# A change to a kernel

A Trainium2 kernel in raw Bass. Each change is traced through the code before it is run; then its result is given, and at the end why.

## The inputs

From the reference program:

~~~python
D_MODEL = 1024
BATCH = 1
SEQ = 256
DEPTH = 1
N_MIXERS = 2
ATT_HEADS = 8
ATT_HEAD_DIM = D_MODEL // ATT_HEADS
MOBA_BLOCK = 256
MOBA_TOPK = 3
MOBA_QUERY_CHUNK = 32
MLSTM_HEADS = 8
MLSTM_DV = D_MODEL // MLSTM_HEADS
MLSTM_DQK = MLSTM_DV // 2
MLSTM_CHUNK = 64
GATE_SOFTCAP = 15.0
D_FF = 4 * D_MODEL
RMS_EPS = 1e-6
N_ATTN_LAYERS = (DEPTH + N_MIXERS - 1) // N_MIXERS
N_MLSTM_LAYERS = DEPTH // N_MIXERS
DEPTH_2 = 2
CHUNK = 64
Q_BLOCK = 128
HEAD_DIM = 64
CONV_WIDTH = D_MODEL // 2
LRU_WIDTH = D_MODEL // 2
CONV_GROUPS = CONV_WIDTH // HEAD_DIM
LRU_HEADS = LRU_WIDTH // HEAD_DIM
SHORT_CONV_K = 3
LRU_CONV_K = 4
RG_C = 8.0
SB_HEADS = D_MODEL // HEAD_DIM
D_FF_2 = ((8 * D_MODEL // 3 + 255) // 256) * 256
N_MOD = 6
EPS = 1e-6
_drawn_inputs = setup_inputs
def setup_inputs(seed=0):
    out = dict(first_inputs(seed))
    for name, value in second_inputs(seed + 1).items():
        if name != "x":
            out[name + "_2"] = value
    return out
def setup_inputs(seed=0):
    import zlib
    import numpy as np
    out = dict(_drawn_inputs(seed))
    spreads = {}
    factors = {'l0_ada_b_2': 2.716,
     'l0_mix_norm_2': 8.0,
     'l0_conv_b_b_2': 64.0,
     'l0_rg_a_w_2': 3.487,
     'l0_rg_a_b_2': 64.0,
     'l0_rg_x_b_2': 64.0,
     'l0_ffn_norm_2': 64.0,
     'l1_ada_b_2': 4.141,
     'l1_mix_norm_2': 64.0,
     'l1_q_norm_2': 64.0,
     'l1_k_norm_2': 64.0,
     'l1_ffn_norm_2': 64.0,
     'l1_w_qkv_2': 2.669,
     'l1_w_out_2': 2.672}
    for name, (base, spread) in spreads.items():
        noise = np.random.default_rng([zlib.crc32(name.encode()), seed]).standard_normal(out[name].shape)
        drawn = base * np.exp(spread * noise) if base else spread * noise
        out[name] = __import__('jax').numpy.asarray(drawn.astype(out[name].dtype))
    for name, factor in factors.items():
        out[name] = (out[name] * factor).astype(out[name].dtype)
    return out
~~~

## The kernel

This version passes the check below. Parts that the changes do not touch are left out, as marked.

~~~python
from contextlib import ExitStack
import concourse.bass as bass
from concourse import mybir
F32 = mybir.dt.float32
F32R = mybir.dt.float32r
ALU = mybir.AluOpType
ACT = mybir.ActivationFunctionType
AX = mybir.AxisListType
P = 128
TOK = 256
NT = TOK // P
D = 1024
KB = D // P
CH = 512
HALF = 256
UNIT = 2048
# ... lines 17 to 23 left out
SB_DH = D // SB_HEADS
# ... lines 25 to 33 left out
U_QKV1 = 0
# ... lines 35 to 43 left out
R_CONV_A, R_CONV_B, R_CONV_BIAS, R_RG_A, R_RG_X, R_LAMBDA, N_ROWS = 0, 3, 7, 8, 9, 10, 11
# ... lines 45 to 66 left out
def block_program(nc, a, out):
    ctx = ExitStack()
    with ctx:
# ... lines 70 to 73 left out
        def sem(name):
            return ctx.enter_context(nc.semaphore(name))
# ... lines 76 to 84 left out
        aT_hi, aT_lo = aT[:, 0, :, :], aT[:, 1, :, :]
        hT_hi = sb("hT_hi", [P, 4, TOK], F32R)
        hT_lo = sb("hT_lo", [P, 4, TOK], F32R)
        gain = sb("gain", [P, 4, D])
# ... lines 89 to 91 left out
        ones = sb("ones", [P, P])
# ... lines 93 to 98 left out
        sums = sb("sums", [P, 2])
        half_sums = sb("half_sums", [P, 4])
        var = sb("var", [P, 2])
        log_var = sb("log_var", [P, 2])
        rstd = sb("rstd", [P, 2])
        ones_r = sb("ones_r", [P, P], F32R)
        half = sb("half", [P, 1])
        eps = sb("eps", [P, 1])
# ... lines 107 to 148 left out
        acc = ps("acc", [P, 4, CH])
# ... lines 150 to 176 left out
        apart = {2 * u + 1: tuple(flat(part) for part in pair) for u, pair in (
# ... lines 178 to 181 left out
            (U_WOUT1 + 2, (aT_hi[:, 0:4, :], aT_lo[:, 0:4, :])))}
# ... lines 183 to 186 left out
        def rounded_part(v):
            return apart[v][0] if v in apart else w_hi[:, slot_of(v), :]
        def rest_part(v):
# ... lines 190 to 193 left out
        def blocks_in(banks):
            return banks.rearrange("p a (b n) -> p a b n", n=TOK)
        def blocks_of(banks):
            return banks.rearrange("p a (b n) -> p b a n", n=TOK)
        NORMS_T = 3, 5
        def norm_banks(k, t):
            if k in NORMS_T:
                return [acc[:, 2 * t, :], acc[:, 2 * t + 1, :]]
            if k == 1:
                return [acc[:, 0, :], acc[:, 1, :]]
            if k == 2:
                return [tp[:, 0, :], tp[:, 1, :]]
            return [ub[:, 0, :], ub[:, 1, :]] if t else [tp[:, 0, :], tp[:, 1, :]]
        x_loaded = [sem("x_loaded0"), sem("x_loaded1")]
        rows_loaded = sem("rows_loaded")
        small_loaded = sem("small_loaded")
        gain_spread = sem("gain_spread")
        gain_loaded = [sem(f"gain_loaded{n}") for n in range(8)]
        w_loaded = [sem(f"w_loaded{n}") for n in range(SLOTS)]
        hi_done = sem("hi_done")
        lo_done = sem("lo_done")
        w_used = sem("w_used")
# ... lines 216 to 229 left out
        consts = sem("consts")
# ... lines 231 to 237 left out
        sq_done = sem("sq_done")
        sq_half = sem("sq_half")
# ... lines 240 to 242 left out
        rstd_done = sem("rstd_done")
        xn_done = sem("xn_done")
        nT_done = sem("nT_done")
        n_hi = sem("n_hi")
        n_lo = sem("n_lo")
# ... lines 248 to 319 left out
        gains = [a["norm_mix_pre"][0], a["norm_mix_post"][0], a["norm_ffn_pre"][0], a["norm_ffn_post"][0],
# ... lines 321 to 328 left out
        def hi_count(v, i=None, per=0):
            return plus(v + 1, i, 2 * per)
        block = ctx.enter_context(nc.Block())
        @block.sync
        def _(sp):
            def load_part(v, n, src, i, per):
                if v >= SLOTS:
                    sp.wait_ge(lo_done, plus(v - SLOTS + 1, i, 2 * per))
                dst = w_raw[:, v % SLOTS, :].rearrange("p (k n) -> p k n", n=n)
                sp.dma_start(dst, src).then_inc(w_loaded[v % SLOTS], 16)
# ... lines 339 to 347 left out
            def down(u, w, row_block, i=None, per=0):
                for q in range(2):
                    load_part(2 * u + q, D, w[:, bass.ds(row_block + q, 1), :], i, per)
# ... lines 351 to 359 left out
            def load_ada(slot, rb, cols_of, before=None, i=None, per=0):
                if before is not None:
                    sp.wait_ge(ada_used, plus(before, i, per))
                layer, third = cols_of
                src = ada_w[layer][:, bass.ds(rb, 1), third * UNIT:(third + 1) * UNIT]
                sp.dma_start(ada_slot[slot].unsqueeze(1), src).then_inc(ada_loaded[slot], 16)
            def load_mix(n):
                if n >= 6:
                    sp.wait_ge(mix_used, n - 5)
                sp.dma_start(mix_slot[n % 6], ada_w[0][:, n // 2, n % 2 * D:(n % 2 + 1) * D]).then_inc(mix_loaded[n % 6], 16)
# ... lines 370 to 379 stand in the diff
            proj_T_half(U_QKV1 + 3, qkv1, QKV_CHUNKS[1] * CH + HALF)
            vectors = [(rows[R_CONV_A:R_CONV_A + 3, :], a["l0_conv_a_w_2"]),
                       (rows[R_CONV_B:R_CONV_B + 4, :], a["l0_conv_b_w_2"]),
                       (rows[R_CONV_BIAS:R_CONV_BIAS + 1, :], a["l0_conv_b_b_2"].rearrange("(a n) -> a n", a=1)),
# ... lines 384 to 387 left out
            for dst, src in vectors:
                sp.dma_start(dst, src).then_inc(rows_loaded, 16)
# ... lines 390 to 393 left out
            sp.wait_ge(consts, 2)
            for g, name in enumerate(("l0_rg_a_w_2", "l0_rg_x_w_2")):
                for e in range(2):
                    q = slice(LRU_HEAD * e, LRU_HEAD * (e + 1))
                    small.append((rg_w[q, g, :, q], a[name].rearrange("(b e) i j -> e i b j", e=2)[e]))
            for c in range(2, 6):
                for h in range(2):
# ... lines 401 to 405 left out
                    if c == 2 and h == 0:
                        sp.wait_ge(nT_done, 4)
                    for n in ((0, 1), (2, 3), (4,), (5,), (6, 7), (8,), (9, 10), (11,))[2 * (c - 2) + h]:
                        load_mix(n)
                for dst, src in small[4 * (c - 2):4 * (c - 1)]:
                    sp.dma_start(dst, src).then_inc(small_loaded, 16)
# ... lines 412 to 419 left out
            sp.wait_ge(o_ready, HEADS)
            sp.wait_ge(mix_used, 16)
# ... lines 422 to 441 left out
            sp.wait_ge(xn_done, 8)
# ... lines 443 to 450 left out
            sp.wait_ge(x_ready, 4)
            load_gain(7)
            def swiglu(layer):
# ... lines 454 to 464 left out
                if layer == 0:
                    sp.wait_ge(x_ready, 6)
# ... lines 467 to 477 left out
            for n, (t, c) in enumerate(parts):
                sp.wait_ge(x_ready, 11 + n)
                sp.dma_start(out[0, t * P:(t + 1) * P, c], x[:, t, c]).then_inc(stored, 16)
            sp.wait_ge(stored, 16 * len(parts))
        @block.gpsimd
        def _(pool):
            n_chain = [0]
            def chained(ins):
                n_chain[0] += 1
                ins.then_inc(pool_chain, 1)
                pool.wait_ge(pool_chain, n_chain[0])
            def start_sums(layer, third, dst=None):
                c = slice(third * UNIT, (third + 1) * UNIT)
                dst = mod[:, c] if dst is None else dst
                chained(pool.memset(dst, 0.0))
                pool.dma_start(dst[0:1, :], ada_b[layer][:, c]).then_inc(ada_bias, 16)
            n_rstd = [0]
            def row_rstd(tiles=(0, 1)):
                for t in tiles:
                    n_rstd[0] += 1
                    pool.wait_ge(sq_done, n_rstd[0])
                    chained(pool.tensor_scalar(var[:, t:t + 1], sums[:, t:t + 1], 1.0 / D, EPS, ALU.mult, ALU.add))
                    pool.tensor_tensor(rstd[:, t:t + 1], var[:, t:t + 1], half[:, 0:1], ALU.pow).then_inc(rstd_done, 1)
            n_half = [0]
            def half_var(t, h):
                n_half[0] += 1
                n_rstd[0] += 1
                pool.wait_ge(sq_half, n_half[0])
                pool.tensor_scalar(var[:, t:t + 1], half_sums[:, 2 * t + h:2 * t + h + 1], EPS, None,
                                   ALU.add).then_inc(var_done, 1)
            pool.memset(eps[:, :], EPS)
            pool.memset(ones[:, :], 1.0).then_inc(consts, 1)
            chained(pool.memset(half[:, :], -0.5))
            chained(pool.memset(ident[:, :], 0.0))
# ... lines 512 to 518 stand in the diff
                              allow_small_or_imprecise_dtypes=True))
            chained(pool.memset(sb_mask[:, :], 0.0))
            pool.affine_select(out=sb_mask[:, :], in_=sb_mask[:, :], compare_op=ALU.is_ge, fill=NEG, base=-1,
                               pattern=[[-1, P]], channel_multiplier=1).then_inc(consts, 1)
            for lo, n, q0 in ((0, P, 0), (P, TOK, P)):
# ... lines 524 to 532 stand in the diff
            half_var(0, 0)
            half_var(1, 0)
            half_var(0, 0)
            half_var(1, 0)
            half_var(0, 0)
            half_var(0, 0)
            half_var(1, 1)
            half_var(1, 0)
# ... lines 541 to 546 left out
            chained(pool.memset(stick_new, 0.0))
# ... lines 548 to 551 left out
        def _(act):
            n_chain = [0]
            def chained(ins):
                n_chain[0] += 1
                ins.then_inc(act_chain, 1)
                act.wait_ge(act_chain, n_chain[0])
            def split_hi(u, i=None, per=0):
                if u >= U_END:
                    return
                for v in range(2 * u, 2 * u + 2):
                    split_part(v, i, per)
            def split_part(v, i=None, per=0):
                act.wait_ge(w_loaded[v % SLOTS], plus(16 * (v // SLOTS + 1), i, 16 * 2 * per // SLOTS))
                if v in before_in_slot:
                    act.wait_ge(w_used, before_in_slot[v] + 1)
                elif v >= SLOTS:
                    act.wait_ge(w_used, plus(v - SLOTS + 1, i, 2 * per))
                act.activation(rounded_part(v), w_raw[:, v % SLOTS, :], ACT.Copy).then_inc(hi_done, 1)
# ... lines 570 to 572 left out
            n_sq = [0]
            def row_square(t, src):
                n_sq[0] += 1
                act.activation(squares[:, t, :], src, ACT.Square, accum_out=sums[:, t:t + 1]).then_inc(sq_done, 1)
            def half_rstd(t, h, first):
                n_sq[0] += 1
                act.wait_ge(sq_done, n_sq[0])
                act.wait_ge(var_done, first)
                chained(act.activation(log_var[:, t:t + 1], half_sums[:, 2 * t + h:2 * t + h + 1], ACT.Ln,
                                       bias=var[:, t:t + 1]))
                act.activation(rstd[:, t:t + 1], log_var[:, t:t + 1], ACT.Exp, scale=-0.5).then_inc(rstd_done, 1)
            def half_square(t, h, src, done):
                act.activation(squares[:, t, h * CH:(h + 1) * CH], src, ACT.Square, scale=D ** -0.5,
                               accum_out=half_sums[:, 2 * t + h:2 * t + h + 1]).then_inc(done, 1)
            n_norm = [0]
            def norm(u, layer=None, parts=(0, 0, 0, 0)):
                k = n_norm[0]
                n_norm[0] += 1
                ada_parts(layer, parts[0], parts[1])
                for t in range(NT):
                    act.wait_ge(x_ready, 2 * (k - 1) + t + 1)
                    row_square(t, x[:, t, :])
                    if k == 4 or t == 1:
                        split_part(2 * u + 2 + t)
                    ada_parts(layer, parts[1 + t], parts[2 + t])
                    if t == 0:
                        norm_hi(k, 0)
# ... lines 600 to 607 stand in the diff
            def ada_parts(layer, n0, n1):
                for n in range(n0, n1):
                    c = ADA_ORDER[layer][n]
                    if layer and c == 10:
                        act.wait_ge(x_ready, 8)
# ... lines 613 to 615 left out
            def copy_chunk(u, bank, ct):
                act.wait_ge(w_used, parts_to(u + 2))
# ... lines 618 to 620 left out
            def copy_features(u, bank, dst, b):
                act.wait_ge(w_used, parts_to(u + 2))
                act.activation(dst[:, b:b + 3:2, :], bank.rearrange("p (b n) -> p b n", n=TOK), ACT.Copy).then_inc(cT_a, 1)
            def copy_T(dst, ct, b, scale=1.0):
                act.wait_ge(cT0, ct + 1)
                act.activation(dst[:, b:b + 2, :], chunk_banks(ct)[:, 0, :].rearrange("p (b n) -> p b n", n=TOK),
                               ACT.Copy, scale=scale).then_inc(cT_a, 1)
# ... lines 628 to 646 stand in the diff
                act.activation(dst[0], src, ACT.Copy).then_inc(ada_hi, 1)
            for step, n in ATT_STEPS:
                if step == "H":
                    split_hi(U_QKV1 + n)
                elif step == "X":
# ... lines 652 to 656 left out
                    chained(act.activation(lam[:, 0, :], cols[:, :, R_LAMBDA], ACT.Abs))
                    act.preload_act_table_set("natural_log_exp_and_others")
                    act.activation(lam[:, 1, :], lam[:, 0, :], ACT.Exp, scale=-1.0).then_inc(lam_exp, 1)
                elif step == "E" and n == 0:
                    copy_chunk(U_QKV1, acc[:, 0, :], T0["qkv1"])
                elif step == "E" and n < 4:
                    copy_features(U_QKV1 + 2 * n, acc[:, 2 * (n % 2), :], qkT, 4 * QKV_CHUNKS[n])
                elif step == "E":
                    copy_v(U_QKV1 + 2 * n, n - 4)
                elif step == "T":
                    copy_T(qkT, T0["qkv1"], 4 * QKV_CHUNKS[n])
                elif step == "A":
                    act.wait_ge(s_max, n + 1)
                    r = n % 4
                    for t, lo, w in ((0, 0, P), (1, P, TOK)):
                        act.activation(prob[:, r, lo:lo + w], prob[:, r, lo:lo + w], ACT.Exp, scale=DH ** -0.5,
                                       bias=att_nmax[:, r, t:t + 1], accum_out=att_sum[:, r, t:t + 1]).then_inc(s_exp, 1)
# ... lines 674 to 676 left out
                elif step == "V":
                    act.wait_ge(o_ready, n + 1)
                    act.activation(aT_hi[:, n, :], o_bank[n][:, 0:TOK], ACT.Copy).then_inc(o_hi, 1)
            def mlp_norm(u):
                n_norm[0] += 1
                act.wait_ge(tile0_first, 1)
# ... lines 683 to 699 stand in the diff
                act.wait_ge(x_half, 2)
# ... lines 701 to 707 stand in the diff
            def mlp_first(u):
                ada_parts(0, 2, 4)
                split_hi(u + 2)
                act.wait_ge(w_used, parts_to(u + 2))
                act.activation(gtok, tp[:, :, :], ACT.Relu).then_inc(act_h, 1)
                split_hi(u + 3)
# ... lines 714 to 716 left out
            def mlp_slice(u, j, i=None):
                split_hi(u + 2, i, 8)
                act.wait_ge(w_used, parts_to(u + 1, i, 8))
                act.wait_ge(h_ready, plus(j, i, 2))
                act.activation(gbuf[:, 0:2, :], ub[:, :, TOK:], ACT.Copy).then_inc(m_rest, 1)
                split_hi(u + 3, i, 8)
                act.wait_ge(w_used, parts_to(u + 2, i, 8))
                act.activation(gbuf[:, 2:4, :], tp[:, :, TOK:], ACT.Copy).then_inc(m_rest, 1)
                split_part(2 * u + 8, i, 8)
# ... lines 726 to 730 left out
                split_part(2 * u + 9, i, 8)
                act.wait_ge(h_ready, plus(j + 1, i, 2))
                if j == NJ_MLP - 1:
                    act.activation(last_h[0], hbuf, ACT.Copy).then_inc(hT_hi_done, 1)
                    split_hi(u + 5)
                    return
                split_hi(u + 5, i, 8)
                act.wait_ge(w_used, parts_to(u + 4, i, 8))
# ... lines 739 to 746 left out
            split_hi(U_WIN)
            def win_norm(u):
                n_norm[0] += 1
                act.wait_ge(half_done, 1)
# ... lines 751 to 767 stand in the diff
                act.wait_ge(x_half, 4)
# ... lines 769 to 775 stand in the diff
            win_norm(U_WIN)
            for step, n in LRU_STEPS:
                if step == "H":
                    split_hi(U_WIN + n)
# ... lines 780 to 794 left out
                elif step == "E" and n == 1:
                    act.wait_ge(w_used, parts_to(U_WIN + 4))
# ... lines 797 to 802 left out
                elif step == "E":
                    act.wait_ge(w_used, parts_to(U_WIN + 2 * n + 2))
                    b = 4 * WIN_CHUNKS[n]
                    banks = ub[:, :, :] if n == 4 else acc[:, 2 * (n % 2):2 * (n % 2) + 2, :]
                    act.activation(uT[:, b:b + 4, :].rearrange("p (b a) n -> p b a n", a=2), blocks_of(banks),
                                   ACT.Copy).then_inc(lru_u, 1)
                elif step == "J":
                    act.wait_ge(lru_p, 1)
                    for b in range(LB):
                        last = act.activation(conv_a[:, b, :], uT[:, 4 + b, :], ACT.Copy,
                                              scale=cols[:, b, R_CONV_A + 2:R_CONV_A + 3])
# ... lines 814 to 840 left out
                elif step == "Z" and n == 0:
                    act.wait_ge(lru_ya, 1)
                    act.activation(aT_hi[:, 0:LB, :], conv_a, ACT.Copy).then_inc(y_hi, 1)
            norm(U_SG0, 1, (0, 0, 2, 4))
            def swiglu(layer):
# ... lines 846 to 849 left out
                def first():
                    split_hi(u + 2)
                    act.wait_ge(w_used, parts_to(u + 2))
# ... lines 853 to 857 left out
                def one(v, j, i=None):
# ... lines 859 to 861 left out
                    act.wait_ge(w_used, parts_to(v + 1, i, 6))
# ... lines 863 to 869 left out
                    act.wait_ge(w_used, parts_to(v + 2, i, 6))
# ... lines 871 to 887 left out
            for step, n in STICK_STEPS:
                if step == "H":
                    split_part(2 * U_QKV2 + n)
                elif step == "Q":
                    act.wait_ge(w_used, parts_to(U_QKV2 + 2 * n + 2))
# ... lines 893 to 896 left out
                elif step == "N":
                    act.wait_ge(qk_ss_done, n + 1)
                    chained(act.activation(qk_rstd[:, :], qk_ss[:, :], ACT.Ln, scale=1.0 / SB_DH, bias=eps[:, 0:1]))
                    act.activation(qk_rstd[:, :], qk_rstd[:, :], ACT.Exp, scale=-0.5).then_inc(qk_rstd_done, 1)
# ... lines 901 to 906 left out
                elif step == "G":
# ... lines 908 to 911 left out
                    act.activation(stick_keep.rearrange("p (h n) -> p h n", h=2), z, ACT.Sigmoid,
                                   scale=-SB_DH ** -0.5).then_inc(z_keep, 1)
                    if n >= 2:
                        act.wait_ge(wT_ready, n - 1)
                    act.activation(stick_w[:, n % 2, :].rearrange("p (h n) -> p h n", h=2), z, ACT.Sigmoid,
                                   scale=SB_DH ** -0.5).then_inc(z_beta, 1)
# ... lines 918 to 924 left out
                elif step == "K":
                    act.wait_ge(ada_used, 40)
                    act.wait_ge(w_used, parts_to(U_WOUT1 + 2))
# ... lines 928 to 931 left out
        def _(dve):
            n_chain = [0]
            def chained(ins):
                n_chain[0] += 1
                ins.then_inc(dve_chain, 1)
                dve.wait_ge(dve_chain, n_chain[0])
            def split_lo(u, i=None, per=0):
                if u >= U_END:
                    return
                for v in range(2 * u, 2 * u + 2):
                    split_part(v, i, per)
            def split_part(v, i=None, per=0):
                dve.wait_ge(hi_done, hi_count(v, i, per))
                dve.tensor_tensor(rest_part(v), w_raw[:, v % SLOTS, :], rounded_part(v).bitcast(F32),
                                  ALU.subtract).then_inc(lo_done, 1)
# ... lines 947 to 951 left out
            n_norm, n_rstd = [0], [0]
            def norm_scale(t, g):
                chained(dve.tensor_tensor(xn[:, t, :], x[:, t, :], g, ALU.mult))
            def norm_rows(t, g, shift, out=0):
                n_rstd[0] += 1
                dve.wait_ge(rstd_done, n_rstd[0])
                src, op, by = (x[:, t, :], ALU.mult, g) if shift is None else (xn[:, t, :], ALU.add, shift)
                for g in range(2):
                    if out:
                        dve.wait_ge(ada_out, out + g + 1)
                    c = slice(g * CH, (g + 1) * CH)
                    dve.scalar_tensor_tensor(xn[:, t, c], src[:, c], rstd[:, t:t + 1], by[:, c], ALU.mult,
                                             op).then_inc(xn_done, 1)
            def norm_lo(t, q):
                k = n_norm[0]
                n_norm[0] += t * q
                dve.wait_ge(n_hi, 4 * k + 2 * t + q + 1)
                part = (slice(None), slice(4 * q, 4 * q + 4), slice(t * P, (t + 1) * P))
                bank_lo(aT_lo[part], aT_hi[part], norm_banks(k, t)[q].rearrange("p (b n) -> p b n", n=P)).then_inc(n_lo, 1)
            half = slice(0, CH), slice(CH, D)
# ... lines 972 to 974 left out
            def added(t, h):
                c = half[h]
                return dve.scalar_tensor_tensor(x[:, t, c], xn[:, t, c], rstd[:, t:t + 1], x[:, t, c], ALU.mult, ALU.add)
            def gained(t, h, g):
# ... lines 979 to 985 stand in the diff
                n_rstd[0] += 1
                dve.wait_ge(rstd_done, n_rstd[0])
# ... lines 988 to 994 stand in the diff
                dve.wait_ge(x_ready, 1)
                norm_rows(0, g, None)
                n_rstd[0] += 1
                dve.wait_ge(rstd_done, n_rstd[0])
# ... lines 999 to 1001 left out
                norm_lo(0, 0)
                norm_lo(0, 1)
                split_part(2 * u + 2)
                dve.wait_ge(x_ready, 2)
                norm_rows(1, g, None)
                split_part(2 * u + 3)
                norm_lo(1, 0)
                norm_lo(1, 1)
            def win_norm(u, g_post, g, shift):
                def residual(t):
                    n_rstd[0] += 1
                    dve.wait_ge(rstd_done, n_rstd[0])
                    dve.wait_ge(post_scaled, 3 + 2 * t)
                    added(t, 0).then_inc(x_half, 1)
                    added(t, 1).then_inc(x_ready, 1)
                    dve.wait_ge(x_half, 3 + t)
# ... lines 1018 to 1024 stand in the diff
                residual(0)
                dve.wait_ge(half_done, 2)
# ... lines 1027 to 1033 stand in the diff
                norm_lo(0, 1)
                dve.wait_ge(norm_scaled, 2)
                norm_rows(1, g, shift)
                split_part(2 * u + 2)
                norm_lo(1, 0)
                norm_lo(1, 1)
                split_part(2 * u + 3)
            def columns(n):
                return slice(0, D) if n is None else slice(n * CH, (n + 1) * CH)
            def gate(t, g, n=None):
                part = columns(n)
                chained(dve.tensor_tensor(xn[:, t, part], acc_tile(t)[:, part], g[:, part], ALU.mult))
            def add_gated(t, n=None):
                part = columns(n)
                return dve.tensor_tensor(x[:, t, part], x[:, t, part], xn[:, t, part], ALU.add)
# ... lines 1049 to 1051 left out
            def gated_out(n, u_end, g_mod):
# ... lines 1053 to 1058 left out
                dve.wait_ge(w_used, parts_to(u_end))
                gated(1, g_mod, 1).then_inc(x_ready, 1)
            def gated_norm(n, u_end, g_mod, g, shift):
# ... lines 1062 to 1070 left out
                dve.wait_ge(w_used, parts_to(u_end))
# ... lines 1072 to 1083 left out
            def gated_norm_halves(n, u_end, g_mod, g, shift, out):
# ... lines 1085 to 1093 left out
                dve.wait_ge(w_used, parts_to(u_end - 1))
# ... lines 1095 to 1098 left out
                dve.wait_ge(w_used, parts_to(u_end))
# ... lines 1100 to 1106 left out
                else:
                    dve.tensor_tensor(xn[:, 1, 0:CH], x[:, 1, 0:CH], g[:, 0:CH], ALU.mult).then_inc(norm_scaled, 1)
                    norm_lo(0, 1)
                    dve.tensor_tensor(xn[:, 1, CH:D], x[:, 1, CH:D], g[:, CH:D], ALU.mult).then_inc(norm_scaled, 1)
# ... lines 1111 to 1116 left out
            def ada(slot, loads, third, col, before, i=None, per=0, step=0, src=None, dst=None):
# ... lines 1118 to 1120 left out
                part = mod[:, third * UNIT:(third + 1) * UNIT] if dst is None else dst
                dve.scalar_tensor_tensor(part, ada_slot[slot] if src is None else src, silu_c[:, bass.ds(col, 1)], part,
                                         ALU.mult, ALU.add).then_inc(ada_used, 1)
            def ada_mix(n):
# ... lines 1125 to 1130 left out
                part = mod[:, n % 2 * D:(n % 2 + 1) * D]
# ... lines 1132 to 1138 left out
            def ada_gain(layer, c, out):
                dve.wait_ge(ada_out, out)
                g = 4 + 2 * layer + (c == 4)
                dve.wait_ge(gain_loaded[g], 16)
                part = mod[:, c * D:(c + 1) * D]
                dve.scalar_tensor_tensor(part, part, 1.0, gain[:, g % 4, :], ALU.add, ALU.mult).then_inc(ada_gain_done, 1)
            def copy_chunk(u, bank, ct):
                dve.wait_ge(w_used, parts_to(u + 2))
# ... lines 1147 to 1149 left out
            def copy_features(u, bank, dst, b):
                dve.wait_ge(w_used, parts_to(u + 2))
                dve.tensor_copy(dst[:, b + 1:b + 4:2, :], bank.rearrange("p (b n) -> p b n", n=TOK)).then_inc(cT_v, 1)
            def copy_T(dst, ct, b, scale=1.0):
                dve.wait_ge(cT1, ct + 1)
                dve.tensor_scalar(dst[:, b + 2:b + 4, :], chunk_banks(ct)[:, 1, :].rearrange("p (b n) -> p b n", n=TOK),
                                  scale, None, ALU.mult).then_inc(cT_v, 1)
            def copy_v(u, n):
                dve.wait_ge(w_used, parts_to(u + 2))
                dve.tensor_copy(vtok[:, 1, n * CH:(n + 1) * CH], acc[:, 2 * n + 1, :]).then_inc(v_v, 1)
            for t in range(NT):
                n_rstd[0] += 1
                dve.wait_ge(rstd_done, n_rstd[0])
                for c in range(2):
                    dve.wait_ge(gain_spread, c + 1)
# ... lines 1165 to 1173 stand in the diff
                chained(dve.tensor_scalar(lam[:, 2, :], e, 2.0, None, ALU.add))
                chained(dve.reciprocal(lam[:, 2, :], lam[:, 2, :]))
                chained(dve.tensor_tensor(s, e, lam[:, 2, :], ALU.mult))
                chained(dve.tensor_tensor(s2, s, s, ALU.mult))
                chained(dve.tensor_scalar(q, s2, 1.0 / 19.0, None, ALU.mult))
                for n in range(8, 0, -1):
                    chained(dve.scalar_tensor_tensor(q, q, 1.0 / (2 * n + 1), s2, ALU.add, ALU.mult))
                chained(dve.scalar_tensor_tensor(q, q, 1.0, s, ALU.add, ALU.mult))
                chained(dve.tensor_scalar(m, cols[:, :, R_LAMBDA], -1.0, 0.0, ALU.mult, ALU.max))
                chained(dve.scalar_tensor_tensor(q, q, 2.0, m, ALU.mult, ALU.add))
                chained(dve.tensor_scalar(lam[:, 8, :], q, RG_C, None, ALU.mult))
                dve.tensor_scalar(lam[:, 9, :], q, -RG_C, None, ALU.mult).then_inc(lam_done, 1)
            def att_max_of(h):
# ... lines 1187 to 1191 left out
                chained(dve.scalar_tensor_tensor(prob[:, r, :], neg_dist[:, :], slope * DH ** 0.5, ub[:, h % 2, 0:SC],
# ... lines 1193 to 1203 left out
            for step, n in ATT_STEPS:
# ... lines 1205 to 1218 left out
                elif step == "S":
                    if n == 0:
                        dve.wait_ge(consts, 5)
# ... lines 1222 to 1226 left out
                elif step == "V":
                    dve.wait_ge(o_hi, n + 1)
                    bank_lo(aT_lo[:, n, :], aT_hi[:, n, :], o_bank[n][:, 0:TOK]).then_inc(o_lo, 1)
            dve.wait_ge(gain_loaded[1], 16)
            dve.wait_ge(gain_loaded[2], 16)
# ... lines 1232 to 1248 left out
            def mlp_sum(j, h, i=None):
                part = gbuf[:, 2 * h:2 * h + 2, :]
                dve.wait_ge(m_rest, plus(2 * j + h - 1, i, 4))
                dve.tensor_tensor(part, part, (ub, tp)[h][:, :, 0:TOK], ALU.add).then_inc(m_sum, 1)
# ... lines 1253 to 1296 left out
            dve.wait_ge(gain_loaded[3], 16)
# ... lines 1298 to 1304 left out
            def conv_taps(dst, src, row, width):
                for s in range(1, width):
                    if s > 1:
                        chained(ins)
                    for b in range(LB):
                        w = cols[:, b, row + width - 1 - s:row + width - s]
                        ins = dve.scalar_tensor_tensor(dst[:, b, s:], src[:, b, :TOK - s], w, dst[:, b, s:],
# ... lines 1312 to 1486 left out
        def _(pe):
            def part_ready(v, i=None, per=0):
                pe.wait_ge(lo_done, plus(v + 1, i, 2 * per))
# ... lines 1490 to 1497 left out
            def project(u, h, bank, i=None, per=0, first=0, operand=None, lo_count=0, parts=(0, 1)):
                op_hi, op_lo = operand or (aT_hi[:, 4 * h:4 * h + 4, :], aT_lo[:, 4 * h:4 * h + 4, :])
                if lo_count:
# ... lines 1501 to 1509 left out
                    for q in range(2):
# ... lines 1511 to 1515 left out
                        last.then_inc(w_used, 1)
                    return
                for q in parts:
# ... lines 1519 to 1522 left out
                    last.then_inc(w_used, 1)
# ... lines 1524 to 1531 left out
            def down(u, h, i=None, per=0, first=False, lo_count=0, final=False, operand=(hT_hi, hT_lo),
                     left=()):
                if final:
# ... lines 1535 to 1551 left out
                    if left:
                        for n in range(2):
                            last = down_block(2 * u - 1, left[0], 1, n, False, False, operand=operand)
                        last.then_inc(w_used, 1)
                    for n in range(2):
                        for k in range(2):
                            hi(1, n, k)
                            last = lo(1, n, k)
                            if n == 1:
                                last.then_inc(w_used, 1)
# ... lines 1562 to 1564 left out
                for k in range(2):
# ... lines 1566 to 1580 left out
                    if not (left and k == 1):
                        last.then_inc(w_used, 1)
            n_norm = [0]
            def norm_T(k, t):
                for g, bank in enumerate(norm_banks(k, t)):
                    pe.wait_ge(xn_done, 4 * k + 2 * t + g + 1)
                    if k in (1, 2) and t == 1:
                        pe.wait_ge(n_lo, 4 * k + g + 1)
                    for b in range(4):
                        last = pe.transpose(bank[:, b * P:(b + 1) * P], xn[:, t, (4 * g + b) * P:(4 * g + b + 1) * P],
                                            ident[:, :])
                    last.then_inc(nT_done, 1)
            def project_T(u, h, banks, i=None, per=0):
                for q in range(2):
# ... lines 1595 to 1604 left out
                    last.then_inc(w_used, 1)
            def project_T_wide(u, banks, i=None, per=0):
                for q in range(2):
# ... lines 1608 to 1617 left out
                    last.then_inc(w_used, 1)
            def entry(u, banks, behind_T0, before_T1, gated=False, ada_parts=0, tile1_out=0):
                k = n_norm[0]
                n_norm[0] += 1
                def products(t, p, op, w, begin=False, end=False):
                    v, blocks = 2 * u + p, 4 if gated else 2
                    part = w(v)
                    for n in range(blocks):
                        b = 4 * (p % 2) + n if gated else 2 * p + n
                        out = banks[t][:, HALF * (p // 2):HALF * (p // 2 + 1)] if gated else banks[t]
                        width = HALF if gated else CH
                        last = pe.matmul(out, op[:, b, t * P:(t + 1) * P], part[:, n * width:(n + 1) * width],
                                         start=begin and n == 0, stop=end and n == blocks - 1)
                    return last
                def half(t, p):
                    pe.wait_ge(n_hi, 4 * k + 2 * t + 1 + (p % 2 if gated else p // 2))
                norm_T(k, 0)
                behind_T0()
                for t in range(NT):
# ... lines 1637 to 1641 left out
                    for p, w in order:
                        half(t, p)
                        if t == 0 and w is hi:
                            pe.wait_ge(hi_done, hi_count(2 * u + p))
# ... lines 1646 to 1648 left out
                    if t == 0:
                        for p in range(4):
                            if p == 2:
                                if gated:
                                    pe.wait_ge(hi_done, hi_count(2 * u + 3))
                                    products(0, 3, aT_hi, hi)
# ... lines 1655 to 1657 left out
                                norm_T(k, 1)
                            pe.wait_ge(n_lo, 4 * k + 1 + (p % 2 if gated else p // 2))
                            products(0, p, aT_lo, rounded_part)
                    elif not gated:
                        pe.wait_ge(n_lo, 4 * k + 3)
                        for p in range(2):
                            products(1, p, aT_lo, rounded_part).then_inc(w_used, 1)
                    else:
                        for p in range(2):
                            pe.wait_ge(n_lo, 4 * k + 3 + p)
                            products(1, p, aT_lo, rounded_part).then_inc(w_used, 1)
                pe.wait_ge(n_lo, 4 * k + 4)
                for p in range(2, 4):
                    part_ready(2 * u + p)
# ... lines 1672 to 1677 stand in the diff
                n = h.shape[-1] // P
                for b in range(n):
                    for t in range(NT):
                        q = (b % 2) * TOK + t * P
                        last = pe.transpose(out[:, b // 2, q:q + P], h[:, t, b * P:(b + 1) * P], ident[:, :])
# ... lines 1683 to 1687 left out
            def out_last(u, order, lo_count=0, sums=()):
                v, h = 2 * u + 4, order[2][1]
                op_hi, op_lo = aT_hi[:, 4 * h:4 * h + 4, :], aT_lo[:, 4 * h:4 * h + 4, :]
                def tile(t, p):
                    return project_tile(v + p, t, 2 * (p % 2), acc[:, 2 * t + p // 2, :], op_hi, op_lo, False, p % 2 == 1)
                if lo_count:
                    for p, t in ((0, 0), (0, 1), (1, 0)):
                        part_ready(v + p)
                        for n in range(2):
                            for w in (rounded_part(v + p), rest_part(v + p)):
# ... lines 1698 to 1700 left out
                    for p, t in ((0, 0), (0, 1), (1, 0)):
# ... lines 1702 to 1705 left out
                        if t == 1:
                            last.then_inc(w_used, 1)
                    last.then_inc(tile0_first, 1)
                else:
                    part_ready(v)
                    tile(0, 0)
                    tile(1, 0).then_inc(w_used, 1)
                    part_ready(v + 1)
                    tile(0, 1).then_inc(tile0_first, 1)
                for p in (2, 3):
                    part_ready(v + p)
                    last = tile(0, p)
                last.then_inc(tile0_done, 1)
                if sums:
                    ada_sums(1, *sums)
                for p in (1, 2, 3):
                    tile(1, p).then_inc(w_used, 1)
            def chunk_T(ct, before):
# ... lines 1724 to 1727 left out
                for g, done in enumerate((cT0, cT1)):
                    for b in range(2):
                        for t in range(NT):
                            last = pe.transpose(chunk_banks(ct)[:, g, b * TOK + t * P:b * TOK + (t + 1) * P],
                                                tokbuf[:, par, t, (2 * g + b) * P:(2 * g + b + 1) * P], ident[:, :])
                    last.then_inc(done, 1)
# ... lines 1734 to 1743 stand in the diff
            def weights_T(h, w):
                for n in range(3):
                    last = pe.transpose(tp[:, h % 2, n * P:(n + 1) * P], w[:, n * P:(n + 1) * P], ident[:, :])
                return last
            def weighted(o, wT, v0, v1):
# ... lines 1749 to 1752 left out
            for step, n in ATT_STEPS:
                if step == "U" and 1 < n < 12:
# ... lines 1755 to 1758 left out
                    if 1 <= c < 4:
                        project_T(U_QKV1 + n, n % 2, [acc[:, 2 * (c % 2) + p, :] for p in range(2)])
                    else:
                        project(U_QKV1 + n, n % 2, lambda t: acc[:, 2 * (c % 2) + t, :])
# ... lines 1763 to 1823 left out
            pe.wait_ge(consts, 2)
# ... lines 1825 to 2018 left out
~~~

## The check

Each version is built for the chip and then run in the instruction-level simulator with its race detector on. The run must end, and the outputs must be finite and agree with the reference within bounds. A version can fail by a data race, a semaphore race, a deadlock, NaN or inf, wrong values, a read of memory that it has not written, or a refusal by the build. The simulator fills memory that was never written with NaN and refuses most reads of bytes that still belong to an earlier tile. The race detector takes semaphore waits and drains, with what follows from them, as order. Queue order serves between TensorE's matmuls and transposes, except in the row-tile case below; on another engine it does not order a compute instruction's write after an earlier compute instruction's read, whatever the distance. It also counts as data races, when nothing orders them, two engines on one PSUM bank and 32-partition quadrant, reads included; two matmuls from different row tiles of one tiling mode into one bank and quadrant; and two Pool instructions in which different Q7 cores both read or both write the same 16 partitions, the cores being counted from each operand's start partition. A wait on an engine's compute instruction covers its earlier compute instructions. Most reads of SBUF or PSUM bytes last written under another tensor's name are refused, padding included.

## Change 1, to the kernel above

~~~diff
--- before.py
+++ after.py
@@ -370,10 +370,11 @@
             def load_gain(n):
                 sp.dma_start(gain[:, n % 4, :], gains[n].partition_broadcast(P)).then_inc(gain_loaded[n], 16)
             def load_x(t):
-                sp.dma_start(x[:, t, :], a["x"][0, t * P:(t + 1) * P, :]).then_inc(x_loaded[t], 16)
+                for h in range(2):
+                    c = slice(h * CH, (h + 1) * CH)
+                    sp.dma_start(x[:, t, c], a["x"][0, t * P:(t + 1) * P, c]).then_inc(x_loaded[t], 16)
             load_x(0)
             proj_half(U_QKV1, qkv1, 0, 0)
-            sp.wait_ge(x_loaded[0], 16)
             load_x(1)
             proj_half(U_QKV1 + 1, qkv1, 0, 1)
             proj_T_half(U_QKV1 + 2, qkv1, QKV_CHUNKS[1] * CH)
@@ -512,7 +513,6 @@
             chained(pool.affine_select(out=ident[:, :], in_=ident[:, :], compare_op=ALU.not_equal, fill=1.0,
                                        base=0, pattern=[[-1, P]], channel_multiplier=1))
             pool.memset(rg_w[:, :, :, :], 0.0).then_inc(consts, 1)
-            n_rstd[0] += NT
             chained(pool.iota(neg_dist[:, 0:P], pattern=[[1, P]], base=0, channel_multiplier=-1,
                               allow_small_or_imprecise_dtypes=True))
             chained(pool.iota(neg_dist[:, P:SC], pattern=[[1, TOK]], base=-P, channel_multiplier=-1,
@@ -524,9 +524,12 @@
                 part = neg_dist[:, lo:lo + n]
                 pool.affine_select(out=part, in_=part, compare_op=ALU.is_ge, fill=NEG, base=q0,
                                    pattern=[[-1, n]], channel_multiplier=1).then_inc(consts, 1)
+            half_var(0, 0)
             for step, n in ATT_STEPS:
                 if step == "E" and n < 3:
                     start_sums(0, n)
+                    if n == 0:
+                        half_var(1, 0)
             pool.wait_ge(o_ready, HEADS)
             pool.wait_ge(mix_used, 11)
             start_sums(1, 0, mod_next)
@@ -600,8 +603,8 @@
                     if t == 0 and k in (3, 5):
                         split_part(2 * u + 2)
                 norm_hi(k, 1)
-            def norm_hi(k, t):
-                for g in range(2):
+            def norm_hi(k, t, groups=(0, 1)):
+                for g in groups:
                     act.wait_ge(nT_done, 4 * k + 2 * t + g + 1)
                     act.activation(aT_hi[:, 4 * g:4 * g + 4, t * P:(t + 1) * P],
                                    norm_banks(k, t)[g].rearrange("p (b n) -> p b n", n=P), ACT.Copy).then_inc(n_hi, 1)
@@ -628,19 +631,23 @@
             def copy_v(u, n):
                 act.wait_ge(w_used, parts_to(u + 2))
                 act.activation(vtok[:, 0, n * CH:(n + 1) * CH], acc[:, 2 * n, :], ACT.Copy).then_inc(v_a, 1)
-            act.dma_start(gain[0:1, 0, :], gains[0].rearrange("(a n) -> a n", a=1)).then_inc(gain_loaded[0], 16)
+            act.dma_start(gain[0:P:P // 2, 0, 0:CH], gains[0].rearrange("(a n) -> a n", a=2)).then_inc(gain_loaded[0], 16)
             def first_norm(u):
                 n_norm[0] += 1
                 act.preload_act_table_set("natural_log_exp_and_others")
-                act.wait_ge(consts, 1)
                 for t in range(NT):
-                    act.wait_ge(x_loaded[t], 16)
-                    row_square(t, x[:, t, :])
-                    act.wait_ge(sq_done, n_sq[0])
-                    chained(act.activation(log_var[:, t:t + 1], sums[:, t:t + 1], ACT.Ln, scale=1.0 / D, bias=eps[:, 0:1]))
-                    act.activation(rstd[:, t:t + 1], log_var[:, t:t + 1], ACT.Exp, scale=-0.5).then_inc(rstd_done, 1)
-                    split_hi(u + t)
-                    norm_hi(0, t)
+                    for h in range(2):
+                        act.wait_ge(x_loaded[t], 16 * (h + 1))
+                        half_square(t, h, x[:, t, h * CH:(h + 1) * CH], (sq_half, sq_done)[h])
+                    half_rstd(t, 1, t + 1)
+                    if t == 0:
+                        split_part(2 * u)
+                        norm_hi(0, 0, (0,))
+                        split_part(2 * u + 1)
+                norm_hi(0, 0, (1,))
+                split_part(2 * u + 2)
+                norm_hi(0, 1)
+                split_part(2 * u + 3)
             first_norm(U_QKV1)
             act.activation(ones_r[:, :], ones[:, :], ACT.Copy)
             def rounded(dst, src):
@@ -683,17 +690,17 @@
                 half_square(0, 0, acc[:, 0, :], sq_half)
                 act.wait_ge(tile0_done, 1)
                 half_square(0, 1, acc[:, 1, :], sq_done)
-                half_rstd(0, 1, 1)
+                half_rstd(0, 1, 3)
                 act.wait_ge(w_used, parts_to(u - 1))
                 half_square(1, 0, acc[:, 2, :], sq_half)
                 act.wait_ge(x_half, 1)
                 half_square(0, 0, x[:, 0, 0:CH], sq_half)
                 act.wait_ge(x_ready, 1)
                 half_square(0, 1, x[:, 0, CH:D], sq_done)
-                half_rstd(0, 1, 3)
+                half_rstd(0, 1, 5)
                 act.wait_ge(post_scaled, 2)
                 half_square(1, 1, acc[:, 3, :], sq_done)
-                half_rstd(1, 1, 2)
+                half_rstd(1, 1, 4)
                 norm_hi(1, 0)
                 split_part(2 * u + 2)
                 split_part(2 * u + 3)
@@ -701,7 +708,7 @@
                 half_square(1, 0, x[:, 1, 0:CH], sq_half)
                 act.wait_ge(x_ready, 2)
                 half_square(1, 1, x[:, 1, CH:D], sq_done)
-                half_rstd(1, 1, 4)
+                half_rstd(1, 1, 6)
                 ada_parts(0, 0, 2)
                 norm_hi(1, 1)
             mlp_norm(U_MLP)
@@ -751,17 +758,17 @@
                 half_square(0, 0, acc[:, 0, :], sq_half)
                 act.wait_ge(tile0_done, 2)
                 half_square(0, 1, acc[:, 1, :], sq_done)
-                half_rstd(0, 1, 5)
+                half_rstd(0, 1, 7)
                 act.wait_ge(x_half, 3)
                 half_square(0, 0, x[:, 0, 0:CH], sq_half)
                 act.wait_ge(x_ready, 3)
                 half_square(0, 1, x[:, 0, CH:D], sq_done)
-                half_rstd(0, 1, 6)
+                half_rstd(0, 1, 8)
                 act.wait_ge(w_used, parts_to(u))
                 half_square(1, 1, acc[:, 3, :], sq_half)
                 act.wait_ge(post_scaled, 4)
                 half_square(1, 0, acc[:, 2, :], sq_done)
-                half_rstd(1, 0, 7)
+                half_rstd(1, 0, 9)
                 norm_hi(2, 0)
                 split_part(2 * u + 2)
                 split_part(2 * u + 3)
@@ -769,7 +776,7 @@
                 half_square(1, 0, x[:, 1, 0:CH], sq_half)
                 act.wait_ge(x_ready, 4)
                 half_square(1, 1, x[:, 1, CH:D], sq_done)
-                half_rstd(1, 1, 8)
+                half_rstd(1, 1, 10)
                 ada_parts(0, 4, 6)
                 norm_hi(2, 1)
                 ada_parts(0, 6, 8)
@@ -979,7 +986,7 @@
                 c = half[h]
                 return dve.tensor_tensor(xn[:, t, c], x[:, t, c], g[:, c], ALU.mult)
             def mlp_norm(u, g_post, g):
-                dve.wait_ge(sq_half, 1)
+                dve.wait_ge(sq_half, 3)
                 scaled(0, 0, g_post)
                 dve.wait_ge(sq_done, n_rstd[0] + 1)
                 scaled(0, 1, g_post).then_inc(post_scaled, 1)
@@ -988,7 +995,7 @@
                 dve.wait_ge(post_scaled, 1)
                 added(0, 0).then_inc(x_half, 1)
                 added(0, 1).then_inc(x_ready, 1)
-                dve.wait_ge(sq_half, 2)
+                dve.wait_ge(sq_half, 4)
                 scaled(1, 0, g_post)
                 dve.wait_ge(w_used, parts_to(u))
                 scaled(1, 1, g_post).then_inc(post_scaled, 1)
@@ -1018,7 +1025,7 @@
                     gained(t, 0, g)
                     dve.wait_ge(x_ready, 3 + t)
                     gained(t, 1, g).then_inc(norm_scaled, 1)
-                dve.wait_ge(sq_half, 5)
+                dve.wait_ge(sq_half, 7)
                 scaled(0, 0, g_post)
                 dve.wait_ge(sq_done, n_rstd[0] + 1)
                 scaled(0, 1, g_post).then_inc(post_scaled, 1)
@@ -1027,7 +1034,7 @@
                 scaled(1, 0, g_post).then_inc(post_scaled, 1)
                 dve.wait_ge(norm_scaled, 1)
                 norm_rows(0, g, shift)
-                dve.wait_ge(sq_half, 7)
+                dve.wait_ge(sq_half, 9)
                 scaled(1, 1, g_post).then_inc(post_scaled, 1)
                 norm_lo(0, 0)
                 residual(1)
@@ -1165,9 +1172,12 @@
                     dve.scalar_tensor_tensor(xn[:, t, c * CH:(c + 1) * CH], x[:, t, c * CH:(c + 1) * CH], rstd[:, t:t + 1],
                                              acc[:, 2 + c, :], ALU.mult, ALU.mult).then_inc(xn_done, 1)
                 if t == 0:
-                    split_lo(U_QKV1)
-                norm_lo(t, 0)
-                norm_lo(t, 1)
+                    split_part(2 * U_QKV1)
+                    norm_lo(0, 0)
+                    split_part(2 * U_QKV1 + 1)
+            norm_lo(0, 1)
+            norm_lo(1, 0)
+            norm_lo(1, 1)
             def lambda_columns():
                 dve.wait_ge(lam_exp, 1)
                 e, s, s2, q, m = (lam[:, n, :] for n in (1, 3, 4, 5, 6))
@@ -1672,6 +1682,54 @@
                     products(0, p, aT_hi, rest_part, end=p == 3)
                     products(1, p, aT_hi, rest_part)
                     products(1, p, aT_lo, rounded_part, end=p == 3).then_inc(w_used, 1)
+            def first_entry(u, banks):
+                n_norm[0] += 1
+                def products(t, p, op, w, begin=False, end=False):
+                    part = w(2 * u + p)
+                    for n in range(2):
+                        last = pe.matmul(banks[t], op[:, 2 * p + n, t * P:(t + 1) * P], part[:, n * CH:(n + 1) * CH],
+                                         start=begin and n == 0, stop=end and n == 1)
+                    return last
+                norm_T(0, 0)
+                for p in range(2):
+                    pe.wait_ge(n_hi, 1)
+                    pe.wait_ge(hi_done, hi_count(2 * u + p))
+                    products(0, p, aT_hi, rounded_part, begin=p == 0)
+                part_ready(2 * u)
+                products(0, 0, aT_hi, rest_part)
+                pe.wait_ge(n_lo, 1)
+                for p in range(2):
+                    products(0, p, aT_lo, rounded_part)
+                part_ready(2 * u + 1)
+                products(0, 1, aT_hi, rest_part)
+                norm_T(0, 1)
+                pe.wait_ge(n_hi, 2)
+                pe.wait_ge(hi_done, hi_count(2 * u + 2))
+                products(0, 2, aT_hi, rounded_part)
+                pe.wait_ge(n_hi, 3)
+                for p in range(2):
+                    products(1, p, aT_hi, rounded_part, begin=p == 0)
+                    products(1, p, aT_hi, rest_part)
+                pe.wait_ge(n_lo, 2)
+                products(0, 2, aT_lo, rounded_part)
+                pe.wait_ge(n_lo, 3)
+                for p in range(2):
+                    products(1, p, aT_lo, rounded_part).then_inc(w_used, 1)
+                pe.wait_ge(n_hi, 4)
+                products(1, 2, aT_hi, rounded_part)
+                part_ready(2 * u + 2)
+                for t in range(NT):
+                    products(t, 2, aT_hi, rest_part)
+                pe.wait_ge(n_lo, 4)
+                products(1, 2, aT_lo, rounded_part).then_inc(w_used, 1)
+                pe.wait_ge(hi_done, hi_count(2 * u + 3))
+                for t in range(NT):
+                    products(t, 3, aT_hi, rounded_part)
+                    products(t, 3, aT_lo, rounded_part)
+                part_ready(2 * u + 3)
+                for t in range(NT):
+                    last = products(t, 3, aT_hi, rest_part, end=True)
+                last.then_inc(w_used, 1)
             def no_sums():
                 return None
             def hidden_T(h, out):
@@ -1734,10 +1792,10 @@
             pe.wait_ge(consts, 1)
             pe.wait_ge(gain_loaded[0], 16)
             for n in range(2):
-                pe.matmul(acc[:, 2 + n, :], ones[0:1, :], gain[0:1, 0, n * CH:(n + 1) * CH], start=True,
-                          stop=True).then_inc(gain_spread, 1)
+                q = slice(n * P // 2, n * P // 2 + 1)
+                pe.matmul(acc[:, 2 + n, :], ones[q, :], gain[q, 0, 0:CH], start=True, stop=True).then_inc(gain_spread, 1)
             pe.wait_ge(consts, 2)
-            entry(U_QKV1, (acc[:, 0, :], acc[:, 1, :]), no_sums, no_sums)
+            first_entry(U_QKV1, (acc[:, 0, :], acc[:, 1, :]))
             def scores(h, q, k):
                 pe.matmul(ub[:, h % 2, 0:P], q[:, 0:P], k[:, 0:P], start=True, stop=True)
                 return pe.matmul(ub[:, h % 2, P:SC], q[:, P:TOK], k[:, :], start=True, stop=True)
~~~

### Trace

1. The hunks in order.
- SP `load_x`: two DMAs per tile, 512 columns each, both `.then_inc(x_loaded[t], 16)`. `sp.wait_ge(x_loaded[0], 16)` is removed.
- Pool: `n_rstd[0] += NT` is removed. `half_var(0, 0)` comes before the ATT loop and `half_var(1, 0)` in its step E 0.
- ACT: `norm_hi` gains `groups`. The gain row goes to partitions 0 and 64, 512 columns each. `first_norm` squares halves through `sq_half`, `sq_done` and `var_done`, without `consts`.
- ACT and DVE: `var_done` thresholds in `mlp_norm` and `win_norm` rise by 2, and so do the DVE `sq_half` thresholds.
- DVE: splits and `norm_lo` are interleaved in the first norm.
- PE: `first_entry` replaces `entry`, and the gain spread reads partitions 0 and 64.

2. Gain row. The destination `gain[0:P:P // 2, 0, 0:CH]` covers partitions 0 and 64. The source `"(a n) -> a n", a=2` gives [2, 512], so the shapes match. For n=0, `q` is 0:1; for n=1 it is 64:65. Both `ones[q, :]` and `gain[q, 0, 0:CH]` start on the same partition, one of the permitted row starts 0/32/64/96. The outputs are `acc` banks 2 and 3, so two row tiles do not share a bank. `gain_loaded[0]` at 16 covers the single DMA. This is legal and ordered.

3. Does removing ACT's `consts` wait expose `ones` or `eps`? `half_rstd(0, 1, 1)` waits `var_done` 1. That increment comes from Pool's `half_var(0, 0)`, which stands after the memsets of `eps` and `ones`. A wait on an engine's compute instruction covers its earlier compute instructions, so the later `ones_r` copy is ordered. The new Ln bias is `var`, not `eps`.

4. Pool counts. `half_var` raises `n_rstd` itself, twice, which replaces the removed `+= NT`. Its first two waits are `sq_half` 1 and 2, and they yield `var_done` 1 and 2. `half_var(1, 0)` sits behind `start_sums(0, 0)`, whose printed memset and DMA need nothing from ACT's second tile. No cycle is seen there.

5. Numerics. `half_square` scales by `D ** -0.5`, so each accumulator holds sum/1024 of its half. `var` is half 0 plus EPS, and Ln takes half 1 with that bias. The result is the mean square plus EPS, then Exp with -0.5. `squares` and `half_sums` are written in disjoint columns for t=0 and t=1. `half_rstd` waits `sq_done` t+1 before reading half 1, and `var_done` before reading `var`.

6. Later thresholds. `first_norm` adds two `sq_half`, so the DVE waits 1, 2, 5, 7 become 3, 4, 7, 9. Pool adds two `var_done`, so ACT's 1, 3, 2, 4 become 3, 5, 4, 6, and 5 to 8 become 7 to 10. All are shifted consistently. `sq_done` still gets one increment per tile.

7. DVE and ACT order. ACT emits hi part 0, then `n_hi` 1, hi part 1, then tile 1's squares and rstd, `n_hi` 2, hi part 2, `n_hi` 3 and 4, hi part 3. DVE emits `xn` tile 0, lo part 0, `n_lo` 1, lo part 1, `xn` tile 1, then `n_lo` 2, 3, 4. `norm_lo` waits `n_hi` 1, 2, 3, 4, with `n_norm` still 0 until (1,1). Is there a cycle with PE? `norm_T(0, 0)` needs `xn_done` 1 and 2, supplied before any PE product. `norm_T(0, 1)` needs `xn_done` 3 and 4, which follow lo part 1. Before that, PE waits only `n_hi` 1, hi 2, lo 2 and `n_lo` 1, all supplied without tile 1. It closes.

8. PE products. Part p takes blocks 2p and 2p+1. Parts 0 and 1 need group 0: `n_hi` 1 for tile 0 and `n_hi` 3 for tile 1. Part 2 of tile 0 waits `n_hi` 2, and of tile 1 `n_hi` 4; the lo products wait `n_lo` 2 and 4. Part 3 follows all of these. Each tile receives hi·hi, hi·rest and lo·hi for p=0 to 3: part 0 of tile 0 is complete before `norm_T(0, 1)`, part 1 likewise, parts 2 and 3 later. `start` is set only on the first matmul of each bank and `stop` on the last. `w_used` rises four times, once each after parts 0, 1, 2 and 3 have had their last product. Transposes go to `tp` and `ub`, not to `acc` 0 or 1. Nothing is missing.

9. Can `x_loaded[t]` at 16 identify the first half? SP issues, with no wait between, `x[:, t, 0:512]` and `x[:, t, 512:1024]`, each adding 16 to the same semaphore. ACT runs `act.wait_ge(x_loaded[t], 16 * (h + 1))`: for t=0, h=0 it waits 16 and then squares columns 0 to 511. Two producers can supply that 16. The Trainium skill's DMA page says that completion is not FIFO per issuing engine, and that two DMAs in flight on one semaphore let an early wait pass on the other's increments, so each in-flight buffer needs its own. Being on one SP queue does not order the two halves' increments. ACT's wait at 32 is sound for h=1, but it comes only after half 0 has been read.

10. Could something else order the two DMAs? The loop body holds only the slice and `dma_start`. The removed SP wait stood after `load_x(0)`, so it would not have separated its halves either. ACT's preceding instruction is a table preload. Nothing else guards the half-0 read for t=0. For t=1 the same pair goes to `x_loaded[1]` and the same wait at 16 recurs. Other printed streaming loads use a semaphore per slot (`w_loaded[v % SLOTS]`, `mix_loaded[n % 6]`); `rows_loaded` and `small_loaded` are shared, but their consuming waits are in lines left out.

11. Later readers of `x`: DVE waits `rstd_done`, which follows ACT's wait at 32, so both halves are ordered for it. The exposure is limited to ACT's first square of each tile. The removed SP wait guarded only when `load_x(1)` and everything behind it on SP was issued; the bytes and semaphore of `load_x(1)` are separate.

12. Weighing. The arithmetic, the counts, the row tiles and `first_entry` close. One fault remains, and it is structural on every schedule: the wait for 16 on `x_loaded[0]` can be met by either in-flight half. The same hole could surface as a data race on `x[:, 0, 0:CH]`, but the ambiguous wait is met first. The forecast is a semaphore race at ACT's first wait, with a small chance that the detector accepts increments from one queue in issue order.

Verdict before the run: it fails with a semaphore race (chance of passing: 12 in 100).

### Result

The version failed with a semaphore race.

~~~text
SemaphoreRace: Activation (I-965) waits for semaphore $100 x_loaded0 >= 16, which can be met by SP (I-52) (incremented it to 16) and also by SP (I-53) (incremented it to 32): on hardware the wait may pass after either.
~~~

## Trying a fix

Step 9 found this fault: SP's I-52 and I-53 are the two half loads that `load_x` puts on `x_loaded0`, and Activation's I-965 is the wait for 16 before the first square. Each half needs its own semaphore, for both tiles, with a wait for 16.

~~~diff
--- before.py
+++ after.py
@@ -205,5 +205,5 @@
                 return [tp[:, 0, :], tp[:, 1, :]]
             return [ub[:, 0, :], ub[:, 1, :]] if t else [tp[:, 0, :], tp[:, 1, :]]
-        x_loaded = [sem("x_loaded0"), sem("x_loaded1")]
+        x_loaded = [sem(f"x_loaded{n}") for n in range(2 * NT)]
         rows_loaded = sem("rows_loaded")
         small_loaded = sem("small_loaded")
@@ -373,5 +373,5 @@
                 for h in range(2):
                     c = slice(h * CH, (h + 1) * CH)
-                    sp.dma_start(x[:, t, c], a["x"][0, t * P:(t + 1) * P, c]).then_inc(x_loaded[t], 16)
+                    sp.dma_start(x[:, t, c], a["x"][0, t * P:(t + 1) * P, c]).then_inc(x_loaded[2 * t + h], 16)
             load_x(0)
             proj_half(U_QKV1, qkv1, 0, 0)
@@ -638,5 +638,5 @@
                 for t in range(NT):
                     for h in range(2):
-                        act.wait_ge(x_loaded[t], 16 * (h + 1))
+                        act.wait_ge(x_loaded[2 * t + h], 16)
                         half_square(t, h, x[:, t, h * CH:(h + 1) * CH], (sq_half, sq_done)[h])
                     half_rstd(t, 1, t + 1)
~~~

Each of the four semaphores now has one producer, so 16 names exactly the half that ACT squares next, and `rstd_done` still follows both halves for DVE. Two more semaphores are taken; the total is not printed, but the message's $100 leaves room likely. The remaining risk is a hidden second fault, such as `gain_spread` raised from two row tiles or an order in `first_entry`, whose counts close on paper. Chance of passing: 82 in 100.

The patched version passed the check.

The pass confirms that one semaphore per half closes the race in the simulator; the patched version was not run on a chip. The patch cures the fault. ACT may still square a first half while the second loads, so no overlap and no part of the change is given up, and two more semaphores are taken. Room for them was a guess, marked likely, which the build bears out.

## Why change 1 failed

The rule: where several DMAs raise one semaphore, an increment that a wait did not count is safe only when it is ordered after the wait or after the increments that were counted. Two DMAs in flight on one semaphore offer neither. The Trainium skill's DMA page warns that a later one's engine completions can fill the count, so a chip could square stale columns; not run here. Before the change each `x_loaded[t]` had a single DMA.

The trace in hindsight. The forecast was right. Step 9 decided it, and step 10 holds: the removed `sp.wait_ge(x_loaded[0], 16)` stood after `load_x(0)` and could not have separated its halves. Step 6 recounts: the DVE `sq_half` waits 1, 2, 5, 7 become 3, 4, 7, 9. Step 8's four `w_used` increments recount too. The patched version alters only the `x_loaded` lines, so its pass bears out, in the simulator, what steps 2 to 8 conclude about row tiles, `var_done` and `first_entry`. Step 12's small chance that the detector accepts increments from one queue in issue order is settled: it does not. No second fault showed. On `rows_loaded` and `small_loaded`, step 10 rightly marks the consuming waits as left out.

To carry over. When several DMAs raise one semaphore and a consumer waits for less than their total, as when a load is split so that work can start on its first piece, check that each increment the wait does not count is ordered after the wait or after the increments it counts. Issue from one queue does not give that order.
